# A change to a kernel

A Trainium2 kernel in Tile. Each change is traced through the code before it is run; then its result is given, and at the end why.

## The inputs

From the reference program:

~~~python
D_MODEL = 1024
BATCH = 1
SEQ = 1024
DEPTH = 1
CHUNK = 64
D_MIX = D_MODEL
ATTN_HEADS = 8
ATTN_KV_HEADS = 2
HEAD_DIM = 64
ATTN_GROUP = ATTN_HEADS // ATTN_KV_HEADS
WINDOW = 128
WIN_CHUNKS = WINDOW // CHUNK
BAND = (WIN_CHUNKS + 1) * CHUNK
D_ATTN = ATTN_HEADS * HEAD_DIM
D_KV = ATTN_KV_HEADS * HEAD_DIM
POOL_WINDOWS = (2, 4, 8, 16)
POOL_GROUPS = len(POOL_WINDOWS)
D_POOL = D_MIX - D_ATTN
POOL_GROUP_DIM = D_POOL // POOL_GROUPS
D_IN = D_ATTN + 2 * D_KV + D_POOL
REL_BUCKETS = 32
REL_MAX_DIST = 128
PEER_KEYS = 128
PEER_EXPERTS = PEER_KEYS * PEER_KEYS
PEER_HEADS = 8
PEER_TOPK = 16
PEER_QDIM = 256
PEER_HALF = PEER_QDIM // 2
PEER_TOKEN_BLOCK = 128
EPS = 1e-6
NEG_INF = -1e30
kernel_name = "hybrid_swa_pool_peer_block"
_drawn_inputs = setup_inputs
def setup_inputs(seed: int = 0) -> dict:
    key = jax.random.key(seed)
    ks = jax.random.split(key, 15)
    n = jax.random.normal
    L = DEPTH
    return {
        "x": n(ks[0], (BATCH, SEQ, D_MODEL), jnp.float32),
        "norm1_g": 1.0 + 0.02 * n(ks[1], (L, D_MODEL), jnp.float32),
        "w_in": n(ks[2], (L, D_MODEL, D_IN), jnp.float32) * D_MODEL ** -0.5,
        "q_norm_g": 1.0 + 0.02 * n(ks[3], (L, HEAD_DIM), jnp.float32),
        "k_norm_g": 1.0 + 0.02 * n(ks[4], (L, HEAD_DIM), jnp.float32),
        "attn_sinks": 0.5 * n(ks[5], (L, ATTN_HEADS), jnp.float32),
        "rel_bias": 0.5 * n(ks[6], (REL_BUCKETS, ATTN_HEADS), jnp.float32),
        "pool_w": n(ks[7], (L, POOL_GROUPS, POOL_GROUP_DIM, POOL_GROUP_DIM), jnp.float32) * POOL_GROUP_DIM ** -0.5,
        "pool_scale": 1.0 + 0.02 * n(ks[8], (L, D_POOL), jnp.float32),
        "w_out": n(ks[9], (L, D_MIX, D_MODEL), jnp.float32) * D_MIX ** -0.5,
        "norm2_g": 1.0 + 0.02 * n(ks[10], (L, D_MODEL), jnp.float32),
        "peer_wq": n(ks[11], (L, D_MODEL, PEER_HEADS * PEER_QDIM), jnp.float32) * D_MODEL ** -0.5,
        "peer_subkeys": n(ks[12], (L, PEER_HEADS, 2, PEER_KEYS, PEER_HALF), jnp.float32) * PEER_HALF ** -0.5,
        "peer_u": n(ks[13], (L, PEER_EXPERTS, D_MODEL), jnp.float32) * D_MODEL ** -0.5,
        "peer_v": n(ks[14], (L, PEER_EXPERTS, D_MODEL), jnp.float32) * (PEER_HEADS * PEER_TOPK) ** -0.5,
    }
def setup_inputs(seed=0):
    import zlib
    import numpy as np
    out = dict(_drawn_inputs(seed))
    spreads = {}
    factors = {'norm1_g': 4.596,
     'q_norm_g': 8.0,
     'k_norm_g': 8.0,
     'attn_sinks': 8.0,
     'pool_scale': 15.73,
     'norm2_g': 64.0,
     'rel_bias': 4.738}
    for name, (base, spread) in spreads.items():
        noise = np.random.default_rng([zlib.crc32(name.encode()), seed]).standard_normal(out[name].shape)
        drawn = base * np.exp(spread * noise) if base else spread * noise
        out[name] = __import__('jax').numpy.asarray(drawn.astype(out[name].dtype))
    for name, factor in factors.items():
        out[name] = (out[name] * factor).astype(out[name].dtype)
    return out
~~~

## The kernel

This version passes the check below. Lines that stand in the diff are not repeated here, as marked.

~~~python
from contextlib import ExitStack
import numpy as np
import concourse.bass as bass
# ... lines 4 to 9 stand in the diff
AF = mybir.ActivationFunctionType
OP = mybir.AluOpType
AX = mybir.AxisListType
T, D, P = 1024, 1024, 128
NT = T // P
DC = D // P
HEADS, HD = 8, 64
WINDOWS = (2, 4, 8, 16)
KEYS, PH, TOPK = 128, 8, 16
NEXP = KEYS * KEYS
# ... lines 20 to 29 stand in the diff
    edges = np.array([8, 12, 16, 23, 32, 46, 64, 91])
    large = 7 + (n[:, None] >= edges[None, :]).sum(1)
    bucket = np.where(rel > 0, 16, 0) + np.where(n < 8, n, np.minimum(large, 15))
    hot = (np.arange(32)[:, None] == bucket[None, :]).astype(np.float32)
    t = np.arange(P)
    band = np.zeros((P, 3, 4, P), np.float32)
    for g, w in enumerate(WINDOWS):
        lag = t[None, :] - t[:, None]
        here = (lag >= 0) & (lag < w)
        band[:, 0, g] = here / np.float32(w)
        band[:, 1, g] = ((lag + P) < w) / np.float32(w)
        band[:, 2, g] = here / np.minimum(t + 1, w).astype(np.float32)[None, :]
        for b in (0, 2):
            band[:, b, g] -= np.eye(P, dtype=np.float32)
    iot = np.broadcast_to(np.arange(16, dtype=np.float32)[:, None], (16, 16)).reshape(1, 256)
    return {
        "hot": hot,
# ... lines 47 to 76 stand in the diff
    kg = const("kg", [P, HD], a["k_g"])
    late = {}
    def late_consts():
        late["band"] = const("band", [P, 3, 4, P], a["band"].rearrange("p (a g t) -> p a g t", a=3, g=4))
        late["poolw"] = const("poolw", [P, 4, P], a["pool_w"].rearrange("g c d -> c g d"))
# ... lines 82 to 108 stand in the diff
                                                     ap=[[RW, P], [1, 256]]))
# ... lines 110 to 132 stand in the diff
        V.tensor_tensor(qn.rearrange("p (h d) -> p h d", d=HD), yq.rearrange("p (h d) -> p h d", d=HD),
                        rq[:, 0:8, None].to_broadcast([P, 8, HD]), op=OP.mult)
        kn = W.tile([P, 128], F32, name="kn")
        k3 = kn.rearrange("p (h d) -> p h d", d=HD)
        V.tensor_tensor(k3, ykv[:, :128].rearrange("p (h d) -> p h d", d=HD),
                        rq[:, 8:10, None].to_broadcast([P, 2, HD]), op=OP.mult)
        V.tensor_tensor(k3, k3, gqk[:, None, :].to_broadcast([P, 2, HD]), op=OP.mult)
        yield
        p = ps()
        for g in range(4):
            E.transpose(p[:, g * P:(g + 1) * P], qn[:, g * P:(g + 1) * P], ident)
        qT = W.tile([P, 4, P], F32, name="w2", bufs=6)
        S.activation(qT.rearrange("p g t -> p (g t)"), p, AF.Copy)
        p = ps()
        E.transpose(p[:, :P], kn, ident)
# ... lines 148 to 154 stand in the diff
        kTs = (carry.get("kT"), kT)
        vs = (carry.get("ykv"), ykv)
        for gp in range(2):
            for j in range(2):
                p = ps().rearrange("p (g k) -> p g k", g=2)
                for g in range(2):
                    for b in blks:
                        E.matmul(p[:, g, b * P:(b + 1) * P], qT[j * 64:(j + 1) * 64, 2 * gp + g, :],
                                 kTs[b][j * 64:(j + 1) * 64, :], start=True, stop=True)
                V.scalar_tensor_tensor(prob[:, j, 2 * gp:2 * gp + 2, c0:], p[:, :, c0:], 0.125,
# ... lines 165 to 177 stand in the diff
            S.activation(pr[:, h, :], pr[:, h, :], AF.Exp, bias=neg[:, h:h + 1], accum_out=den[:, h:h + 1])
        yield
        yield
        V.tensor_tensor(den[:, :8], den[:, :8], den[:, 8:16], op=OP.add)
# ... lines 182 to 188 stand in the diff
                for g in range(4):
# ... lines 190 to 199 stand in the diff
        ypp = carry.get("yp")
        for g in range(4):
            E.matmul(pd[:, g * P:(g + 1) * P], yp[:, g * P:(g + 1) * P], band[:, 2 if i == 0 else 0, g, :],
                     start=True, stop=(i == 0))
            if i:
                E.matmul(pd[:, g * P:(g + 1) * P], ypp[96:128, g * P:(g + 1) * P], band[96:128, 1, g, :],
                         start=False, stop=True)
        dT = W.tile([P, 512], F32, name="w2", bufs=6)
        S.activation(dT, pd, AF.Copy)
        yield
        pg = ps()
        for g in range(4):
            E.matmul(pg[:, g * P:(g + 1) * P], poolw[:, g, :], dT[:, g * P:(g + 1) * P], start=True, stop=True)
        for g in range(4):
            S.activation(cT[:, 4 + g, :], pg[:, g * P:(g + 1) * P], AF.Copy, scale=pscale[:, g:g + 1])
# ... lines 215 to 220 stand in the diff
        V.tensor_tensor(cand[:, :, :64].rearrange("p h (a b) -> p h a b", a=4),
                        v4[:, :, 0, 0:4, None].to_broadcast([P, PH, 4, 16]),
                        v4[:, :, 1, None, :].to_broadcast([P, PH, 4, 16]), op=OP.add)
        V.tensor_tensor(cand[:, :, 64:].rearrange("p h (a b) -> p h a b", a=12),
                        v4[:, :, 0, 4:, None].to_broadcast([P, PH, 12, 4]),
                        v4[:, :, 1, None, 0:4].to_broadcast([P, PH, 12, 4]), op=OP.add)
        ixf = W.tile([P, PH, 2, 16], F16, name="ixf", bufs=1)
        V.tensor_copy(ixf.rearrange("p h s j -> p (h s j)"), ix.rearrange("p a j -> p (a j)"))
        yield
        best = W.tile([P, PH, 16], F32, name="best", bufs=1)
        pos = W.tile([P, PH, 16], U32, name="pos", bufs=1)
        for h in range(PH):
            top16(cand[:, h, :], best[:, h, :], pos[:, h, :], CW)
            if h % 2:
                yield
        flat = lambda t: t.rearrange("p h r -> p (h r)")
        sh = W.tile([P, 2, 128], U32, name="sh", bufs=1)
        V.tensor_scalar(sh[:, 0, :], flat(pos), 4, None, op0=OP.logical_shift_right)
# ... lines 239 to 256 stand in the diff
                V.tensor_tensor(hit[:, :, :n, :], hit[:, :, :n, :], hit[:, :, n:2 * n, :], op=OP.add)
# ... lines 258 to 431 stand in the diff
    g = {k: np.asarray(v) for k, v in inputs.items()}
    cc = np.ascontiguousarray
    x = g["x"][0]
    order = [h for q in range(4) for h in (q, q + 4)]
    w_in = g["w_in"][0]
    w_q = w_in[:, :512].reshape(D, HEADS, HD)[:, order].reshape(D, 512)
# ... lines 438 to 443 stand in the diff
        "g1": cc(g["norm1_g"][0].reshape(DC, P).T),
        "w_in": cc(np.concatenate([w_q, w_in[:, 512:]], axis=1)),
        "q_g": rep(g["q_norm_g"][0]),
        "k_g": rep(g["k_norm_g"][0]),
        "sinks": rep(g["attn_sinks"][0]),
        "rel_bias": cc(g["rel_bias"]),
        "pool_w": cc(g["pool_w"][0]),
        "pool_scale": cc(g["pool_scale"][0].reshape(4, P).T),
        "w_out": cc(np.concatenate([w_oa, w_out[512:]], axis=0)),
# ... lines 453 to 460 stand in the diff
    a = {k: nc.dram_tensor(k, v.shape, mybir.dt.from_np(v.dtype), kind="ExternalInput").ap()
         for k, v in arrays.items()}
    a["out"] = nc.dram_tensor("out", (T, D), F32, kind="ExternalOutput").ap()
    with tile.TileContext(nc) as tc, ExitStack() as ctx:
        body(tc, ctx, a)
    r = _run(nc, [arrays], core_ids=[0])
    return r.results[0]["out"].reshape(1, T, D)
~~~

## The check

Each version is built for the chip and then run in the instruction-level simulator with its race detector on. The run must end, and the outputs must be finite and agree with the reference within bounds. A version can fail by a data race, a semaphore race, a deadlock, NaN or inf, wrong values, a read of memory that it has not written, or a refusal by the build. The simulator fills memory that was never written with NaN and refuses most reads of bytes that still belong to an earlier tile. Tile gives a tile its slot at its first write; tiles of one tag take their slots in the order in which the code first writes them, while other ready work may be reordered; a deadlock over slots is found when the kernel is built.

## Change 1, to the kernel above

~~~diff
--- before.py
+++ after.py
@@ -4,6 +4,8 @@
 import concourse.tile as tile
 from concourse import mybir
 F32 = mybir.dt.float32
+F32R = mybir.dt.float32r
+BF16 = mybir.dt.bfloat16
 F16 = mybir.dt.float16
 I32 = mybir.dt.int32
 U32 = mybir.dt.uint32
@@ -20,10 +22,20 @@
 EPS = 1e-6
 NEG = -1e30
 LOW = -3.0e38
+COUNTS = (60, 110, 53)
+EARLY = 0.8
 RW = 384
 CW = 112
 GROUP = 2
+GATHERED = (0, 6, 7)
+DENSE = (1, 2, 3, 4, 5)
+ND = len(DENSE)
+DT = ND * P
+NH = DT // 2
 GBUFS = 5
+CHUNK = 4
+TCH = 32
+NTC = DT // TCH
 def shape_consts():
     rel = np.arange(RW) - 255
     n = np.abs(rel)
@@ -47,30 +59,100 @@
         "band": band.reshape(P, 3 * 4 * P),
         "ident": np.eye(P, dtype=np.float32),
         "iot": np.ascontiguousarray(np.broadcast_to(iot, (P, 256))),
+        "iote": np.ascontiguousarray(np.broadcast_to(
+            np.arange(P, dtype=np.float32)[None, :, None], (P, P, 8))).reshape(P, P * 8),
     }
 def body(tc, ctx, a):
     nc = tc.nc
     DR = ctx.enter_context(tc.tile_pool(name="dram", bufs=1, space=bass.MemoryType.DRAM))
     C = ctx.enter_context(tc.tile_pool(name="consts", bufs=1))
     G = ctx.enter_context(tc.tile_pool(name="gather", bufs=GBUFS))
+    PS = ctx.enter_context(tc.tile_pool(name="psum", bufs=1, space=bass.MemoryType.PSUM))
+    V, S, E, Q = nc.vector, nc.scalar, nc.tensor, nc.gpsimd
+    pools = {}
+    def ps():
+        return PS.tile([P, 512], F32, name="ps", bufs=6)
+    x1d = DR.tile([T, D], F32, name="x1d")
+    h2d = DR.tile([T, D], F32, name="h2d")
+    h2Td = DR.tile([ND, P, D], F32, name="h2Td")
+    gd = DR.tile([KEYS // CHUNK, P, NTC, CHUNK, TCH], F32, name="gd")
+    EX = {}
+    out = a["out"]
+    gathers = [(i, s, k) for i in GATHERED for s in range(2) for k in range(128)]
+    tabs = (a["u"], a["v"])
+    st = {"issued": 0, "done": 0, "credit": 0.0}
+    rows = {}
+    def issue(upto):
+        while st["issued"] < min(upto, len(gathers)):
+            i, s, k = gathers[st["issued"]]
+            if i not in EX:
+                return
+            r = G.tile([P, D], F32, name="row")
+            Q.indirect_dma_start(out=r, out_offset=None, in_=tabs[s],
+                                 in_offset=bass.IndirectOffsetOnAxis(ap=EX[i][0][:, k:k + 1], axis=0))
+            rows[st["issued"]] = r
+            st["issued"] += 1
+    def gather_step():
+        n = st["done"]
+        if n >= len(gathers) or gathers[n][0] not in EX:
+            return False
+        i, s, k = gathers[n]
+        if k == 0:
+            tmp = G.tile([P, D], F32, name="row")
+            nc.sync.dma_start(tmp, (x1d if s else h2d)[i * P:(i + 1) * P, :])
+            st["vec"] = PS.tile([P, D], F32, name="vec")
+            S.activation(st["vec"], tmp, AF.Copy)
+            if s == 0:
+                st["act"] = G.tile([P, P], F32, name="act", bufs=2)
+        issue(n + GBUFS - 1)
+        r = rows.pop(n)
+        vec = st["vec"]
+        if s == 0:
+            V.scalar_tensor_tensor(r, r, 1.0, vec, op0=OP.mult, op1=OP.mult, accum_out=st["act"][:, k:k + 1])
+            if k == P - 1:
+                gl = G.tile([P, P], F32, name="act", bufs=2)
+                S.activation(gl, st["act"], AF.Gelu)
+                V.tensor_tensor(gl, gl, EX[i][1], op=OP.mult)
+                st["gl"] = gl
+        else:
+            V.scalar_tensor_tensor(vec, r, st["gl"][:, k:k + 1], vec, op0=OP.mult, op1=OP.add)
+            if k == P - 1:
+                o = G.tile([P, D], F32, name="row")
+                S.activation(o, vec, AF.Copy)
+                nc.sync.dma_start(out[i * P:(i + 1) * P, :], o)
+        st["done"] += 1
+        return True
+    def flow(x):
+        st["credit"] += x
+        while st["credit"] >= 1:
+            st["credit"] -= 1
+            if not gather_step():
+                st["credit"] = 0.0
+    with ExitStack() as c1:
+        front(tc, c1, a, locals())
+    with ExitStack() as c2:
+        back(tc, c2, a, locals())
+    while gather_step():
+        pass
+def front(tc, ctx, a, env):
+    nc = tc.nc
+    C, PS, DR, EX, ps, flow = (env[k] for k in ("C", "PS", "DR", "EX", "ps", "flow"))
+    x1d, h2d, h2Td, gd = (env[k] for k in ("x1d", "h2d", "h2Td", "gd"))
+    V, S, E, Q = nc.vector, nc.scalar, nc.tensor, nc.gpsimd
     W = ctx.enter_context(tc.tile_pool(name="work", bufs=2))
-    PS = ctx.enter_context(tc.tile_pool(name="psum", bufs=8, space=bass.MemoryType.PSUM))
-    ctx.enter_context(tc.manual_schedule())
-    V, S, E, Q = nc.vector, nc.scalar, nc.tensor, nc.gpsimd
-    def ps():
-        return PS.tile([P, 512], F32, name="ps")
-    def const(name, shape, src, dt=F32, eng=None):
-        t = C.tile(shape, dt, name=name)
-        (eng or nc.sync).dma_start(t, src)
+    def const(name, shape, src, dt=F32):
+        t = W.tile(shape, dt, name=name, bufs=1)
+        nc.sync.dma_start(t, src)
         return t
-    def wload(src, name="w"):
-        t = W.tile([P, DC, 512], F32, name="w")
+    def wload(src, name):
         n = src.shape[1]
+        t = W.tile([P, DC, 256], F32, name=name, bufs=2)
         nc.sync.dma_start(t[:, :, :n], src.rearrange("(c p) n -> p c n", p=P))
         return t
+    def wchunks(src):
+        return [src[:, c:c + 256] for c in range(0, src.shape[1], 256)]
     ident = const("ident", [P, P], a["ident"])
     g1c = const("g1c", [P, DC], a["g1"])
-    hot = const("hot", [32, RW], a["hot"])
     relb = const("relb", [32, HEADS], a["rel_bias"])
     sinkb = const("sinkb", [P, HEADS], a["sinks"])
     qg = const("qg", [P, HD], a["q_g"])
@@ -82,27 +164,32 @@
         late["pscale"] = const("pscale", [P, 4], a["pool_scale"])
         late["g2b"] = const("g2b", [P, D], a["g2"])
         late["skT"] = const("skT", [P, 2 * PH, KEYS], a["skT"].rearrange("h d n -> d h n"))
-        late["iotf"] = const("iotf", [P, 256], a["iot"])
-        t = C.tile([P, 256], F16, name="iot")
-        V.tensor_copy(t, late["iotf"])
-        late["iot"] = t
-    half = C.tile([P, 16], F32, name="half")
+        f = W.tile([P, D], F32, name="h2", bufs=1)
+        nc.sync.dma_start(f[:, :256], a["iot"])
+        late["iot"] = W.tile([P, 256], F16, name="iot", bufs=1)
+        V.tensor_copy(late["iot"], f[:, :256])
+        f = W.tile([P, D], F32, name="h2", bufs=1)
+        nc.sync.dma_start(f, a["iote"])
+        late["iote"] = W.tile([P, P, 8], BF16, name="iote", bufs=1)
+        V.tensor_copy(late["iote"].rearrange("p e t -> p (e t)"), f)
+    half = W.tile([P, 16], F32, name="half", bufs=1)
     V.memset(half, -0.5)
-    gqk = C.tile([P, HD], F32, name="gqk")
+    gqk = W.tile([P, HD], F32, name="gqk", bufs=1)
     V.tensor_mul(gqk, qg, kg)
-    bias = C.tile([P, HEADS, 256], F32, name="bias")
+    bias = W.tile([P, HEADS, 256], F32, name="bias", bufs=1)
     def make_bias():
-        rep = W.tile([P, D], F32, name="junk", bufs=1)[0:32, :].rearrange("p (h n) -> p h n", h=HEADS)
+        rep = W.tile([P, 2048], F32, name="prob", bufs=1)[0:32, :D].rearrange("p (h n) -> p h n", h=HEADS)
         for h in range(HEADS):
             V.tensor_copy(rep[:, h, :], relb[:, h:h + 1].to_broadcast([32, P]))
+        hot = W.tile([P, 512], F32, name="w2", bufs=6)
+        nc.sync.dma_start(hot[0:32, :RW], a["hot"])
         skew = DR.tile([HEADS, P * (RW + 1)], F32, name="skew")
         for h in range(HEADS):
             p = ps()
-            E.matmul(p[:, :RW], rep[:, h, :], hot, start=True, stop=True)
+            E.matmul(p[:, :RW], rep[:, h, :], hot[0:32, :RW], start=True, stop=True)
             tr = W.tile([P, 512], F32, name="w2", bufs=6)
             S.activation(tr[:, :RW], p[:, :RW], AF.Copy)
-            nc.sync.dma_start(
-                skew[h].rearrange("(p c) -> p c", c=RW + 1)[:, :RW], tr[:, :RW])
+            nc.sync.dma_start(skew[h].rearrange("(p c) -> p c", c=RW + 1)[:, :RW], tr[:, :RW])
         for h in range(HEADS):
             src = skew[h]
             nc.sync.dma_start(bias[:, h, :], bass.AP(tensor=src.tensor, offset=src.offset + 127,
@@ -110,23 +197,19 @@
         V.memset(bias[0:64, :, 192:256], NEG)
         V.memset(bias[64:128, :, 0:64], NEG)
     def rpow(ss, n, scale):
-        r = W.tile([P, 16], F32, name="rs", bufs=8)
+        r = W.tile([P, 16], F32, name="rs", bufs=10)
         V.tensor_scalar(r[:, :n], ss, scale, EPS, op0=OP.mult, op1=OP.add)
-        r2 = W.tile([P, 16], F32, name="rs", bufs=8)
+        r2 = W.tile([P, 16], F32, name="rs", bufs=10)
         Q.tensor_tensor(r2[:, :n], r[:, :n], half[:, :n], op=OP.pow)
         return r2
-    x_nat = a["x"]
-    h2d = DR.tile([T, D], F32, name="h2d")
-    x1d = DR.tile([T, D], F32, name="x1d")
     carry = {}
-    EX = {}
-    def attn(i, rstd, yq, ykv, yp, xt):
-        sq = W.tile([P, D], F32, name="junk", bufs=1)[:, :640]
+    def attn(i, yq, ykv, yp):
+        sq = W.tile([P, 2048], F32, name="prob", bufs=1)
         S.activation(sq[:, :512], yq, AF.Square)
-        S.activation(sq[:, 512:], ykv[:, :128], AF.Square)
-        yield
-        ss = W.tile([P, 16], F32, name="rs", bufs=8)
-        V.tensor_reduce(ss[:, :10], sq.rearrange("p (h d) -> p h d", d=HD), AX.X, OP.add)
+        S.activation(sq[:, 512:640], ykv[:, :128], AF.Square)
+        yield
+        ss = W.tile([P, 16], F32, name="rs", bufs=10)
+        V.tensor_reduce(ss[:, :10], sq[:, :640].rearrange("p (h d) -> p h d", d=HD), AX.X, OP.add)
         rq = rpow(ss[:, :10], 10, 1.0 / HD)
         yield
         qn = W.tile([P, 512], F32, name="w2", bufs=6)
@@ -148,7 +231,7 @@
         kT = W.tile([P, P], F32, name="kT", bufs=3)
         S.activation(kT, p[:, :P], AF.Copy)
         yield
-        prob = W.tile([P, 2, 4, 256], F32, name="prob", bufs=1)
+        prob = W.tile([P, 2048], F32, name="prob", bufs=1).rearrange("p (j g k) -> p j g k", j=2, g=4)
         b4 = bias.rearrange("p (j g) k -> p j g k", j=2)
         c0 = 128 if i == 0 else 0
         blks = (1,) if i == 0 else (0, 1)
@@ -165,13 +248,13 @@
                                        b4[:, j, 2 * gp:2 * gp + 2, c0:], op0=OP.mult, op1=OP.add)
                 yield
         pr = prob.rearrange("p j g k -> p (j g) k")[:, :, c0:]
-        mx = W.tile([P, 16], F32, name="rs", bufs=8)
+        mx = W.tile([P, 16], F32, name="rs", bufs=10)
         V.tensor_reduce(mx[:, :8], pr, AX.X, OP.max)
         V.tensor_tensor(mx[:, :8], mx[:, :8], sinkb, op=OP.max)
-        neg = W.tile([P, 16], F32, name="rs", bufs=8)
+        neg = W.tile([P, 16], F32, name="rs", bufs=10)
         V.tensor_scalar(neg[:, :8], mx[:, :8], -1.0, None, op0=OP.mult)
         V.tensor_tensor(neg[:, 8:16], sinkb, mx[:, :8], op=OP.subtract)
-        den = W.tile([P, 16], F32, name="rs", bufs=8)
+        den = W.tile([P, 16], F32, name="rs", bufs=10)
         yield
         S.activation(den[:, 8:16], neg[:, 8:16], AF.Exp)
         for h in range(8):
@@ -182,7 +265,7 @@
         V.reciprocal(den[:, :8], den[:, :8])
         V.tensor_tensor(pr, pr, den[:, :8, None].to_broadcast([P, 8, 256 - c0]), op=OP.mult)
         yield
-        po = ps()
+        pTs = {}
         for j in range(2):
             for b in blks:
                 p = ps()
@@ -190,10 +273,14 @@
                     E.transpose(p[:, g * P:(g + 1) * P], prob[:, j, g, b * P:(b + 1) * P], ident)
                 pT = W.tile([P, 512], F32, name="w2", bufs=6)
                 S.activation(pT, p, AF.Copy)
-                E.matmul(po[j * 64:(j + 1) * 64, :], vs[b][:, 128 + j * 64:128 + (j + 1) * 64], pT,
+                pTs[j, b] = pT
+                yield
+        po = ps()
+        for j in range(2):
+            for b in blks:
+                E.matmul(po[j * 64:(j + 1) * 64, :], vs[b][:, 128 + j * 64:128 + (j + 1) * 64], pTs[j, b],
                          start=(b == blks[0]), stop=(b == 1))
-                yield
-        cT = W.tile([P, DC, P], F32, name="cT", bufs=GROUP)
+        cT = W.tile([P, DC, P], F32, name="T8", bufs=2)
         S.activation(cT[:, 0:4, :].rearrange("p g t -> p (g t)"), po, AF.Copy)
         band, poolw, pscale = late["band"], late["poolw"], late["pscale"]
         pd = ps()
@@ -215,6 +302,88 @@
         carry["kT"], carry["ykv"], carry["yp"] = kT, ykv, yp
         carry["cT", i] = cT
         yield
+    def stage1(tiles):
+        xs, xts, rs = {}, {}, {}
+        for i in tiles:
+            xs[i] = W.tile([P, D], F32, name="x", bufs=GROUP)
+            nc.sync.dma_start(xs[i], a["x"][i * P:(i + 1) * P, :])
+            xts[i] = W.tile([P, DC, P], F32, name="T8", bufs=2)
+            nc.sync.dma_start(xts[i], a["xT"].rearrange("(c p) t -> p c t", p=P)[:, :, i * P:(i + 1) * P])
+        wi = wchunks(a["w_in"])
+        wt = [wload(wi[0], "w1"), wload(wi[1], "w1")]
+        for i in tiles:
+            junk = W.tile([P, 2048], F32, name="prob", bufs=1)[:, :D]
+            ss = W.tile([P, 16], F32, name="rs", bufs=10)
+            S.activation(junk, xs[i], AF.Square, accum_out=ss[:, :1])
+            for d in range(DC):
+                S.activation(xts[i][:, d, :], xts[i][:, d, :], AF.Copy, scale=g1c[:, d:d + 1])
+            r = rpow(ss[:, :1], 1, 1.0 / D)
+            rs[i] = W.tile([P, 1], F32, name="rstd", bufs=2 * GROUP)
+            V.tensor_copy(rs[i], r[:, :1])
+            yield
+        if tiles[0] == 0:
+            make_bias()
+            late_consts()
+        Y = {i: (W.tile([P, 512], F32, name="yq", bufs=GROUP), W.tile([P, 256], F32, name="ykv", bufs=GROUP + 1),
+                 W.tile([P, 512], F32, name="yp", bufs=GROUP + 1)) for i in tiles}
+        where = ((0, 0), (0, 256), (1, 0), (2, 0), (2, 256))
+        for c in range(5):
+            w = wt.pop(0)
+            for i in tiles:
+                p = ps()
+                for d in range(DC):
+                    E.matmul(p[:, :256], xts[i][:, d, :], w[:, d, :], start=(d == 0), stop=(d == DC - 1))
+                b, o = where[c]
+                S.activation(Y[i][b][:, o:o + 256], p[:, :256], AF.Copy, scale=rs[i])
+                yield
+            if c + 2 < 5:
+                wt.append(wload(wi[c + 2], "w1"))
+        wo = wchunks(a["w_out"])
+        wt = [wload(wo[0], "w1"), wload(wo[1], "w1")]
+        for i in tiles:
+            yield from attn(i, *Y[i])
+        cTs = {i: carry.pop(("cT", i)) for i in tiles}
+        for c in range(4):
+            w = wt.pop(0)
+            for i in tiles:
+                p = ps()
+                for k in range(DC):
+                    E.matmul(p[:, :256], cTs[i][:, k, :], w[:, k, :], start=(k == 0), stop=(k == DC - 1))
+                yield
+                V.tensor_tensor(xs[i][:, c * 256:(c + 1) * 256], p[:, :256], xs[i][:, c * 256:(c + 1) * 256],
+                                op=OP.add)
+            if c + 2 < 4:
+                wt.append(wload(wo[c + 2], "w1"))
+        for m, i in enumerate(tiles):
+            nc.sync.dma_start(x1d[i * P:(i + 1) * P, :], xs[i])
+            junk = W.tile([P, 2048], F32, name="prob", bufs=1)[:, :D]
+            ss = W.tile([P, 16], F32, name="rs", bufs=10)
+            S.activation(junk, xs[i], AF.Square, accum_out=ss[:, :1])
+            yield
+            r = rpow(ss[:, :1], 1, 1.0 / D)
+            yield
+            h2 = W.tile([P, D], F32, name="h2", bufs=1)
+            V.scalar_tensor_tensor(h2, xs[i], r[:, 0:1], late["g2b"], op0=OP.mult, op1=OP.mult)
+            if i in GATHERED:
+                nc.sync.dma_start(h2d[i * P:(i + 1) * P, :], h2)
+            yield
+            h2T = W.tile([P, DC, P], F32, name="h2T", bufs=2)
+            for hf in range(2):
+                p = ps()
+                for d in range(4):
+                    E.transpose(p[:, d * P:(d + 1) * P], h2[:, (hf * 4 + d) * P:(hf * 4 + d + 1) * P], ident)
+                S.activation(h2T[:, hf * 4:hf * 4 + 4, :], p.rearrange("p (d t) -> p d t", d=4), AF.Copy)
+            if i in DENSE:
+                nc.sync.dma_start(h2Td[DENSE.index(i)], h2T.rearrange("p c t -> p (c t)"))
+            carry["h2T", i] = h2T
+            yield
+    def top16(src, val, ind, n):
+        V.max(val[:, 0:8], src)
+        V.max_index(ind[:, 0:8], val[:, 0:8], src)
+        rest = W.tile([P, 128], F32, name="rest", bufs=2)
+        V.match_replace(rest[:, :n], val[:, 0:8], src, LOW)
+        V.max(val[:, 8:16], rest[:, :n])
+        V.max_index(ind[:, 8:16], val[:, 8:16], rest[:, :n])
     def topk(i, vv, ix):
         v4 = vv.rearrange("p (h s) j -> p h s j", s=2)
         cand = W.tile([P, PH, CW], F32, name="cand", bufs=1)
@@ -239,18 +408,17 @@
         V.tensor_scalar(sh[:, 1, :], flat(pos), 2, None, op0=OP.logical_shift_right)
         ij = W.tile([P, 2, 128], F16, name="ij", bufs=1)
         V.scalar_tensor_tensor(ij[:, 0, :], sh[:, 1, :], -12.0, sh[:, 0, :], op0=OP.add, op1=OP.max)
-        st = W.tile([P, 128], F32, name="st", bufs=1)
-        V.tensor_scalar(st, ij[:, 0, :], 4.0, 48.0, op0=OP.mult, op1=OP.add)
-        V.scalar_tensor_tensor(st, ij[:, 0, :], 16.0, st, op0=OP.mult, op1=OP.min)
-        V.tensor_tensor(ij[:, 1, :], flat(pos), st, op=OP.subtract)
-        yield
-        iot = late["iot"]
-        e12 = W.tile([P, 2, 128], F16, name="e12", bufs=1)
+        tm = W.tile([P, 128], F32, name="tm", bufs=1)
+        V.tensor_scalar(tm, ij[:, 0, :], 4.0, 48.0, op0=OP.mult, op1=OP.add)
+        V.scalar_tensor_tensor(tm, ij[:, 0, :], 16.0, tm, op0=OP.mult, op1=OP.min)
+        V.tensor_tensor(ij[:, 1, :], flat(pos), tm, op=OP.subtract)
+        yield
+        e12 = W.tile([P, 2, 128], F32, name="e12", bufs=1)
         for s in range(2):
             hit = W.tile([P, PH, 16, 16], F16, name="hit", bufs=1)
             sel = ij[:, s, :].rearrange("p (h r) -> p h r", h=PH)
             V.tensor_tensor(hit, sel[:, :, None, :].to_broadcast([P, PH, 16, 16]),
-                            iot.rearrange("p (i r) -> p i r", i=16)[:, None, :, :].to_broadcast([P, PH, 16, 16]),
+                            late["iot"].rearrange("p (i r) -> p i r", i=16)[:, None, :, :].to_broadcast([P, PH, 16, 16]),
                             op=OP.is_equal)
             V.tensor_tensor(hit, hit, ixf[:, :, s, :, None].to_broadcast([P, PH, 16, 16]), op=OP.mult)
             for n in (8, 4, 2):
@@ -258,174 +426,227 @@
             V.tensor_tensor(e12[:, s, :].rearrange("p (h r) -> p h r", h=PH), hit[:, :, 0, :], hit[:, :, 1, :],
                             op=OP.add)
             yield
-        idx = W.tile([P, 128], I32, name="idx", bufs=NT)
-        V.scalar_tensor_tensor(idx, e12[:, 0, :], float(KEYS), e12[:, 1, :], op0=OP.mult, op1=OP.add)
-        gate = W.tile([P, PH, 16], F32, name="gate", bufs=NT)
+        keep = i in GATHERED
+        gate = (C if keep else W).tile([P, PH, 16], F32, name=f"gate{i}" if keep else "gate", bufs=1)
         V.tensor_tensor(gate, best, best[:, :, 0:1].to_broadcast([P, PH, 16]), op=OP.subtract)
+        if keep:
+            idx = C.tile([P, 128], I32, name=f"idx{i}", bufs=1)
+            V.scalar_tensor_tensor(idx, e12[:, 1, :], float(KEYS), e12[:, 0, :], op0=OP.mult, op1=OP.add)
         yield
         S.activation(gate, gate, AF.Exp)
         yield
-        sm = W.tile([P, 16], F32, name="rs", bufs=8)
+        sm = W.tile([P, 16], F32, name="rs2", bufs=2)
         V.tensor_reduce(sm[:, :8], gate, AX.X, OP.add)
         V.reciprocal(sm[:, :8], sm[:, :8])
         V.tensor_tensor(gate, gate, sm[:, :8, None].to_broadcast([P, PH, 16]), op=OP.mult)
-        EX[i] = (idx, gate.rearrange("p h r -> p (h r)"))
-        yield
-    def top16(src, val, ind, n):
-        V.max(val[:, 0:8], src)
-        V.max_index(ind[:, 0:8], val[:, 0:8], src)
-        rest = W.tile([P, 128], F32, name="rest", bufs=2)
-        V.match_replace(rest[:, :n], val[:, 0:8], src, LOW)
-        V.max(val[:, 8:16], rest[:, :n])
-        V.max_index(ind[:, 8:16], val[:, 8:16], rest[:, :n])
-    def phase_a(tiles):
-        n = len(tiles)
-        xs, xts, rs = {}, {}, {}
-        for i in tiles:
-            xs[i] = W.tile([P, D], F32, name="x", bufs=GROUP)
-            nc.sync.dma_start(xs[i], x_nat[i * P:(i + 1) * P, :])
-            xts[i] = W.tile([P, DC, P], F32, name="xT", bufs=GROUP)
-            nc.sync.dma_start(xts[i], a["xT"].rearrange("(c p) t -> p c t", p=P)[:, :, i * P:(i + 1) * P])
-        wts = {}
-        wts[0] = wload(a["w_in"][:, 0:512])
-        for i in tiles:
-            junk = W.tile([P, D], F32, name="junk", bufs=1)
-            ss = W.tile([P, 16], F32, name="rs", bufs=8)
-            S.activation(junk, xs[i], AF.Square, accum_out=ss[:, :1])
-            r = rpow(ss[:, :1], 1, 1.0 / D)
-            rs[i] = W.tile([P, 1], F32, name="rstd", bufs=2 * GROUP)
-            V.tensor_copy(rs[i], r[:, :1])
-            yield
-        if tiles[0] == 0:
-            make_bias()
-            late_consts()
-        Y = {i: [None] * 3 for i in tiles}
-        names = ("yq", "ykv", "yp")
-        widths = (512, 256, 512)
-        starts = (0, 512, 768)
-        for c in range(3):
-            w = wts[c]
-            if c < 2:
-                wts[c + 1] = wload(a["w_in"][:, starts[c + 1]:starts[c + 1] + widths[c + 1]])
-            for d in range(DC):
-                V.tensor_scalar(w[:, d, :widths[c]], w[:, d, :widths[c]], g1c[:, d:d + 1], None, op0=OP.mult)
-                if d % 2:
-                    yield
-            for i in tiles:
-                p = ps()
-                for d in range(DC):
-                    E.matmul(p[:, :widths[c]], xts[i][:, d, :], w[:, d, :widths[c]], start=(d == 0), stop=(d == DC - 1))
-                y = W.tile([P, widths[c]], F32, name=names[c], bufs=GROUP + (c > 0))
-                S.activation(y, p[:, :widths[c]], AF.Copy, scale=rs[i])
-                Y[i][c] = y
-                yield
-        wo = [wload(a["w_out"][:, 0:512]), wload(a["w_out"][:, 512:])]
-        for i in tiles:
-            yield from attn(i, rs[i], *Y[i], xs[i])
-        for i in tiles:
-            cT = carry.pop(("cT", i))
-            for hf in range(2):
-                p = ps()
-                for k in range(DC):
-                    E.matmul(p, cT[:, k, :], wo[hf][:, k, :], start=(k == 0), stop=(k == DC - 1))
-                yield
-                V.tensor_tensor(xs[i][:, hf * 512:(hf + 1) * 512], p, xs[i][:, hf * 512:(hf + 1) * 512], op=OP.add)
-            nc.sync.dma_start(x1d[i * P:(i + 1) * P, :], xs[i])
-            yield
-        h2T = W.tile([P, DC, GROUP * P], F32, name="h2T", bufs=1)
-        wq = {0: wload(a["wq"][:, 0:512]), 1: wload(a["wq"][:, 512:1024])}
-        for m, i in enumerate(tiles):
-            junk = W.tile([P, D], F32, name="junk", bufs=1)
-            ss = W.tile([P, 16], F32, name="rs", bufs=8)
-            S.activation(junk, xs[i], AF.Square, accum_out=ss[:, :1])
-            yield
-            r = rpow(ss[:, :1], 1, 1.0 / D)
-            yield
-            h2 = W.tile([P, D], F32, name="h2", bufs=1)
-            V.scalar_tensor_tensor(h2, xs[i], r[:, 0:1], late["g2b"], op0=OP.mult, op1=OP.mult)
-            nc.sync.dma_start(h2d[i * P:(i + 1) * P, :], h2)
-            yield
-            for hf in range(2):
-                p = ps()
-                for d in range(4):
-                    E.transpose(p[:, d * P:(d + 1) * P], h2[:, (hf * 4 + d) * P:(hf * 4 + d + 1) * P], ident)
-                S.activation(h2T[:, hf * 4:hf * 4 + 4, m * P:(m + 1) * P], p.rearrange("p (d t) -> p d t", d=4), AF.Copy)
-            yield
+        if keep:
+            EX[i] = (idx, gate.rearrange("p h r -> p (h r)"))
+        else:
+            p = ps()
+            for s in range(2):
+                E.transpose(p[:, s * P:(s + 1) * P], e12[:, s, :], ident)
+            E.transpose(p[:, 2 * P:3 * P], gate.rearrange("p h r -> p (h r)"), ident)
+            ekT = W.tile([P, 2, P], BF16, name="ekT", bufs=3)
+            S.activation(ekT.rearrange("p s t -> p (s t)"), p[:, :2 * P], AF.Copy)
+            gT = W.tile([P, P], F32, name="gT", bufs=3)
+            S.activation(gT, p[:, 2 * P:3 * P], AF.Copy)
+            carry["G", i] = (ekT, gT)
+        yield
+    def stage2(tiles):
+        wqs = wchunks(a["wq"])
+        wt = [wload(wqs[0], "wb"), wload(wqs[1], "wb")]
         vv = {i: W.tile([P, 2 * PH, 16], F32, name="vv", bufs=GROUP) for i in tiles}
         ix = {i: W.tile([P, 2 * PH, 16], U32, name="ix", bufs=GROUP) for i in tiles}
-        for c in range(4):
-            qT = W.tile([P, 4, GROUP * P], F32, name="qT2", bufs=1)
-            w = wq[c]
-            for u in range(4):
-                p = ps()
-                for d in range(DC):
-                    E.matmul(p[:, :n * P], w[:, d, u * P:(u + 1) * P], h2T[:, d, :n * P],
-                             start=(d == 0), stop=(d == DC - 1))
-                S.activation(qT[:, u, :n * P], p[:, :n * P], AF.Copy)
-                yield
-            if c + 2 < 4:
-                wq[c + 2] = wload(a["wq"][:, (c + 2) * 512:(c + 3) * 512])
+        for c in range(8):
+            qT = W.tile([P, 2, GROUP, P], F32, name="s2", bufs=3)
+            w = wt.pop(0)
+            p = ps()
+            for u in range(2):
+                for m, i in enumerate(tiles):
+                    for d in range(DC):
+                        E.matmul(p[:, (u * 2 + m) * P:(u * 2 + m + 1) * P], w[:, d, u * P:(u + 1) * P],
+                                 carry["h2T", i][:, d, :], start=(d == 0), stop=(d == DC - 1))
+            S.activation(qT.rearrange("p u m t -> p (u m t)"), p, AF.Copy)
+            if c + 2 < 8:
+                wt.append(wload(wqs[c + 2], "wb"))
+            yield
+            p = ps()
             for m, i in enumerate(tiles):
-                p = ps()
-                for u in range(4):
-                    E.matmul(p[:, u * KEYS:(u + 1) * KEYS], qT[:, u, m * P:(m + 1) * P],
-                             late["skT"][:, c * 4 + u, :], start=True, stop=True)
-                sc = W.tile([P, 4, KEYS], F32, name="sc", bufs=2)
-                S.activation(sc.rearrange("p u n -> p (u n)"), p, AF.Copy)
-                yield
-                for u in range(4):
-                    top16(sc[:, u, :], vv[i][:, c * 4 + u, :], ix[i][:, c * 4 + u, :], KEYS)
+                for u in range(2):
+                    E.matmul(p[:, (m * 2 + u) * KEYS:(m * 2 + u + 1) * KEYS], qT[:, u, m, :],
+                             late["skT"][:, c * 2 + u, :], start=True, stop=True)
+            sc = W.tile([P, 512], F32, name="s2", bufs=3)
+            S.activation(sc, p, AF.Copy)
+            yield
+            for m, i in enumerate(tiles):
+                for u in range(2):
+                    top16(sc[:, (m * 2 + u) * KEYS:(m * 2 + u + 1) * KEYS], vv[i][:, c * 2 + u, :],
+                          ix[i][:, c * 2 + u, :], KEYS)
                     yield
         for i in tiles:
             yield from topk(i, vv[i], ix[i])
-    out = a["out"]
-    gathers = [(i, s, k) for i in range(NT) for s in range(2) for k in range(128)]
-    rows = {}
-    state = {"n": 0}
-    tabs = (a["u"], a["v"])
-    def issue(upto):
-        while state["n"] < min(upto, len(gathers)):
-            i, s, k = gathers[state["n"]]
-            r = G.tile([P, D], F32, name="row")
-            Q.indirect_dma_start(out=r, out_offset=None, in_=tabs[s],
-                                 in_offset=bass.IndirectOffsetOnAxis(ap=EX[i][0][:, k:k + 1], axis=0))
-            rows[state["n"]] = r
-            state["n"] += 1
+    def gates(i):
+        j = DENSE.index(i)
+        ekT, gT = carry["G", i]
+        for q in range(P // TCH):
+            sg = W.tile([P, KEYS, TCH], F32, name="stage", bufs=1)
+            for r in range(TCH // 8):
+                t0 = q * TCH + r * 8
+                ob = []
+                for s in range(2):
+                    o = W.tile([P, P, 8], BF16, name=f"ob{s}", bufs=1)
+                    V.tensor_tensor(o, ekT[:, s, None, t0:t0 + 8].to_broadcast([P, P, 8]), late["iote"],
+                                    op=OP.is_equal)
+                    ob.append(o.rearrange("p e t -> p t e"))
+                yield
+                o1 = W.tile([P, 8, P], F32, name="of1", bufs=1)
+                S.activation(o1, ob[0], AF.Copy)
+                o2 = W.tile([P, 8, P], F32, name="of2", bufs=1)
+                V.tensor_tensor(o2, ob[1], gT[:, t0:t0 + 8, None].to_broadcast([P, 8, P]), op=OP.mult)
+                yield
+                for h in range(2):
+                    p = ps()
+                    for t in range(4):
+                        E.matmul(p[:, t * KEYS:(t + 1) * KEYS], o1[:, h * 4 + t, :], o2[:, h * 4 + t, :],
+                                 start=True, stop=True)
+                    S.activation(sg[:, :, r * 8 + h * 4:r * 8 + h * 4 + 4], p.rearrange("p (t e) -> p e t", t=4),
+                                 AF.Copy)
+                yield
+            nc.sync.dma_start(gd[:, :, j * (P // TCH) + q].rearrange("c p e t -> p c (e t)"),
+                              sg.rearrange("p (c e) t -> p c (e t)", e=CHUNK))
+            yield
+    def chain(gens):
+        for g in gens:
+            yield from g
+    def merge(parts, tick):
+        parts = [[g, n, 0] for g, n in parts]
+        total = max(n for _, n, _ in parts)
+        for s in range(total):
+            for part in parts:
+                while part[2] * total < (s + 1) * part[1]:
+                    part[2] += 1
+                    next(part[0], None)
+            flow(tick)
+        for part in parts:
+            for _ in part[0]:
+                pass
     groups = [list(range(g, g + GROUP)) for g in range(0, NT, GROUP)]
-    for _ in phase_a(groups[0]):
-        pass
-    steps = 256 * GROUP
-    gen = None
-    made = 0
-    for n, (i, s, k) in enumerate(gathers):
-        if n % steps == 0:
-            g = n // steps
-            gen = phase_a(groups[g + 1]) if g + 1 < len(groups) else iter(())
-            made = 0
-        pos = n % steps
-        while made < (pos + 1) * 150 // int(steps * 0.93) and next(gen, "end") != "end":
-            made += 1
-        if pos > int(steps * 0.96):
-            for _ in gen:
-                pass
-        if s == 0 and k == 0:
-            h2 = W.tile([P, D], F32, name="gh2", bufs=1)
-            nc.scalar.dma_start(h2, h2d[i * P:(i + 1) * P, :])
-            acc = W.tile([P, D], F32, name="acc", bufs=1)
-            nc.scalar.dma_start(acc, x1d[i * P:(i + 1) * P, :])
-            act = W.tile([P, 128], F32, name="act")
-        issue(n + GBUFS)
-        r = rows.pop(n)
-        if s == 0:
-            V.scalar_tensor_tensor(r, r, 1.0, h2, op0=OP.mult, op1=OP.mult, accum_out=act[:, k:k + 1])
-            if k == 127:
-                gl = W.tile([P, 128], F32, name="gl")
-                S.activation(gl, act, AF.Gelu)
-                V.tensor_tensor(gl, gl, EX[i][1], op=OP.mult)
-        else:
-            V.scalar_tensor_tensor(acc, r, gl[:, k:k + 1], acc, op0=OP.mult, op1=OP.add)
-            if k == 127:
-                nc.sync.dma_start(out[i * P:(i + 1) * P, :], acc)
+    n1, n2, ng = COUNTS
+    with tc.manual_schedule():
+        merge([(stage1(groups[0]), n1)], 0)
+        for k in range(len(groups)):
+            parts = [(stage2(groups[k]), n2)]
+            if k + 1 < len(groups):
+                parts.append((stage1(groups[k + 1]), n1))
+            if k:
+                ds = [i for i in groups[k - 1] if i in DENSE]
+                if ds:
+                    parts.append((chain([gates(i) for i in ds]), ng * len(ds)))
+            merge(parts, EARLY)
+def back(tc, ctx, a, env):
+    nc = tc.nc
+    PS, ps, flow, st, gathers = (env[k] for k in ("PS", "ps", "flow", "st", "gathers"))
+    x1d, h2Td, gd, out = (env[k] for k in ("x1d", "h2Td", "gd", "out"))
+    V, S, E, Q = nc.vector, nc.scalar, nc.tensor, nc.gpsimd
+    B = ctx.enter_context(tc.tile_pool(name="dense", bufs=1, reuse_waits="tile"))
+    ctx.enter_context(tc.manual_schedule())
+    NCH = KEYS // CHUNK
+    raw, us, vs, gts = {}, {}, {}, {}
+    def load(kind, b):
+        t = B.tile([P, D], F32, name="raw", bufs=3)
+        nc.sync.dma_start(t, (a["uT"][b].rearrange("p c e -> p (c e)") if kind == "u"
+                              else a["v"][b * KEYS:(b + 1) * KEYS, :]))
+        raw[kind, b] = t
+    def split(kind, b):
+        t = raw.pop((kind, b))
+        hi = B.tile([P, D], F32R, name=kind + "h", bufs=2 if kind == "u" else CHUNK)
+        lo = B.tile([P, D], F32R, name=kind + "l", bufs=2 if kind == "u" else CHUNK)
+        S.activation(hi, t, AF.Copy)
+        Q.tensor_tensor(lo, t, hi, op=OP.subtract)
+        (us if kind == "u" else vs)[b] = (hi, lo)
+    def gload(c):
+        g = B.tile([P, NTC, CHUNK, TCH], F32, name="g", bufs=2)
+        nc.sync.dma_start(g.rearrange("p n e t -> p (n e t)"), gd[c].rearrange("p n e t -> p (n e t)"))
+        gts[c] = g
+    hh = B.tile([P, DC, DT], F32R, name="hh")
+    hl = B.tile([P, DC, DT], F32R, name="hl")
+    acc = B.tile([P, ND, D], F32, name="acc")
+    for j in range(ND):
+        t = B.tile([P, D], F32, name="raw", bufs=3)
+        nc.sync.dma_start(t, h2Td[j])
+        t3 = t.rearrange("p (c n) -> p c n", c=DC)
+        S.activation(hh[:, :, j * P:(j + 1) * P], t3, AF.Copy)
+        V.tensor_tensor(hl[:, :, j * P:(j + 1) * P], t3, hh[:, :, j * P:(j + 1) * P], op=OP.subtract)
+    gload(0)
+    load("u", 0)
+    split("u", 0)
+    for j, i in enumerate(DENSE):
+        nc.sync.dma_start(acc[:, j, :], x1d[i * P:(i + 1) * P, :])
+    ws = {}
+    rate = (len(gathers) - st["done"]) / (KEYS * 12.0)
+    pace = lambda us_: flow(rate * us_)
+    def u_block(b):
+        if b + 1 < KEYS:
+            load("u", b + 1)
+        load("v", b)
+        uh, ul = (t.rearrange("p (c e) -> p c e", c=DC) for t in us.pop(b))
+        if b % CHUNK == 0 and b // CHUNK + 1 < NCH:
+            gload(b // CHUNK + 1)
+        pa = []
+        for n in range(2):
+            p = ps()
+            for k, (l, r) in enumerate(((uh, hh), (uh, hl), (ul, hh))):
+                for d in range(DC):
+                    E.matmul(p[:, :NH], l[:, d, :], r[:, d, n * NH:(n + 1) * NH],
+                             start=(k == 0 and d == 0), stop=(k == 2 and d == DC - 1))
+            pa.append(p)
+        pace(2)
+        if b + 1 < KEYS:
+            split("u", b + 1)
+        g = gts[b // CHUNK]
+        wr = B.tile([P, DT], F32, name="wr", bufs=2)
+        wh = B.tile([P, DT], F32R, name="wh", bufs=CHUNK + 1)
+        wl = B.tile([P, DT], F32R, name="wl", bufs=CHUNK + 1)
+        hn = NTC // 2
+        for n in range(2):
+            S.activation(pa[n][:, :NH], pa[n][:, :NH], AF.Gelu)
+        pace(1)
+        for n in range(2):
+            V.tensor_tensor(wr[:, n * NH:(n + 1) * NH].rearrange("p (n t) -> p n t", t=TCH),
+                            pa[n][:, :NH].rearrange("p (n t) -> p n t", t=TCH),
+                            g[:, n * hn:(n + 1) * hn, b % CHUNK, :], op=OP.mult)
+        if b % CHUNK or not b:
+            split("v", b)
+        S.activation(wh, wr, AF.Copy)
+        pace(3)
+        V.tensor_tensor(wl, wr, wh, op=OP.subtract)
+        ws[b] = (wh, wl)
+    def v_chunk(c):
+        blocks = range(c * CHUNK, (c + 1) * CHUNK)
+        for j in range(ND):
+            for hf in range(2):
+                p = ps()
+                for m, b in enumerate(blocks):
+                    wh, wl = ws[b]
+                    vh, vl = vs[b]
+                    for k, (l, r) in enumerate(((wh, vh), (wl, vh), (wh, vl))):
+                        E.matmul(p, l[:, j * P:(j + 1) * P], r[:, hf * 512:(hf + 1) * 512],
+                                 start=(m == 0 and k == 0), stop=(m == CHUNK - 1 and k == 2))
+                pace(2.4)
+                V.tensor_tensor(acc[:, j, hf * 512:(hf + 1) * 512], p, acc[:, j, hf * 512:(hf + 1) * 512], op=OP.add)
+        for b in blocks:
+            ws.pop(b)
+            vs.pop(b)
+        gts.pop(c)
+    for c in range(NCH):
+        for b in range(c * CHUNK, (c + 1) * CHUNK):
+            u_block(b)
+            if b % CHUNK == 0 and c:
+                v_chunk(c - 1)
+                split("v", b)
+    v_chunk(NCH - 1)
+    for j, i in enumerate(DENSE):
+        nc.sync.dma_start(out[i * P:(i + 1) * P, :], acc[:, j, :])
 def kernel(**inputs):
     import concourse.bacc as _bacc
     from concourse.bass_utils import run_bass_kernel_spmd as _run
@@ -438,6 +659,8 @@
     w_out = g["w_out"][0]
     w_oa = w_out[:512].reshape(HEADS, HD, D)[order].reshape(512, D)
     rep = lambda v: cc(np.broadcast_to(v.reshape(1, -1), (P, v.size)))
+    u4 = g["peer_u"][0].reshape(KEYS, KEYS, D)
+    v4 = g["peer_v"][0].reshape(KEYS, KEYS, D)
     arrays = {
         "x": cc(x),
         "xT": cc(x.T),
@@ -453,8 +676,9 @@
         "g2": rep(g["norm2_g"][0]),
         "wq": cc(g["peer_wq"][0]),
         "skT": cc(g["peer_subkeys"][0].reshape(2 * PH, KEYS, P).transpose(0, 2, 1)),
-        "u": cc(g["peer_u"][0]),
-        "v": cc(g["peer_v"][0]),
+        "u": cc(u4.transpose(1, 0, 2).reshape(NEXP, D)),
+        "v": cc(v4.transpose(1, 0, 2).reshape(NEXP, D)),
+        "uT": cc(u4.reshape(KEYS, KEYS, DC, P).transpose(1, 3, 2, 0)),
     }
     arrays.update(shape_consts())
     nc = _bacc.Bacc("TRN2", target_bir_lowering=False, num_devices=1)
~~~

### Trace

**Step 1. Hunks in order.**
- Constants and dtypes: GATHERED (0,6,7), DENSE (1..5), DT=640, NH=320, NTC=20, CHUNK=4, TCH=32. New constant "iote".
- `body`: DRAM tiles x1d, h2d, h2Td, gd. PSUM `ps` takes 6 bufs and `vec` is [P,1024] fp32. G holds `row` (5) and `act` (2). The gather routines move here.
- `front`: constants move into W; `prob`, `T8` and `h2` become shared tags; phase_a splits into stage1 and stage2; `gates` and `merge` are new.
- `topk`: e12 becomes fp32, the index order is swapped, and dense tiles get ekT and gT.
- `back`: dense expert matmuls on F32R hi/lo pairs, pool "dense".
- Host: u and v permuted, uT added.

**Step 2. PSUM and SBUF space.** `ps` takes 6 banks and `vec` 4096 B, which is 2 banks: 8 of 8.

W in bytes: ident 512, g1c/relb/sinkb 96, qg/kg 512, band 6144, poolw 2048, pscale 32 padded, g2b 4096, skT 8192, h2 4096, iot 512, iote 2048, half 64, gqk 256, bias 8192, which gives 36800. Then prob 8192, w2 12288, rs 640, kn 1024, kT 1536, T8 8192, x 8192, w1 16384, rstd 128 padded, yq 4096, ykv 3072, yp 6144, h2T 8192 bring it to 114880. Then rest 1024, cand 3584, ixf 512, best 512, pos 512, sh 1024, ij 512, tm 512, e12 1024, hit 4096, gate 512, rs2 128, ekT 1536, gT 1536, wb 16384, vv and ix 4096, s2 6144 bring it to 158528. Stage 16384, ob 4096, of1 and of2 8192 end at 187200.

C adds 3072 and G 21504: 211776. The Trainium skill gives about 208 KiB usable, so about 1,200 bytes remain. It fits narrowly.

`back`: raw 12288, u 16384, v 32768, g 20480, hh/hl 40960, acc 20480, wr 5120, wh/wl 25600 make 174080. With C and G that is 198656, which fits.

**Step 3. Gather slots.** Can `row` block itself? At n=0, tmp is written and consumed, then `issue(4)` makes rows 0..3: at most 5 tiles. In a middle step rows n..n+2 live and n+3 is issued. At n=511 (tile 6, s=1, k=127), rows 512..514 live and `o` is written; then tmp for tile 7; then row 515 is issued. A strict rotation would give row 515 the slot of row 512, still unread. Allocation from a free pool gives it the slot of `o` or tmp, whose accessors are all earlier in the code. The described allocator takes free slots, so the count of live tiles, at most 5, decides.

**Step 4. The same question in `make_bias`.** `hot` takes one of six `w2` slots, and eight `tr` tiles follow while the matmuls still read `hot[0:32, :RW]`. Rotation would stall at tr number 5. From a free pool, tr 5 reuses an earlier tr's slot once its skew DMA ends. It carries the same dependence on the allocator as step 3, and it closes the same way.

**Step 5. `vec` operands.** `V.scalar_tensor_tensor(vec, r, st["gl"]..., vec)` has one PSUM tensor input and one SBUF input, within the skill's limit of one. Its output is fp32. ACT fills `vec` from SBUF. GpSimd touches only r, t, hi, lo and rpow's tiles, all in SBUF.

**Step 6. Tiles shared across merged generators.** Does stage1(k+1) overwrite h2T while stage2(k) reads it? stage2 yields 6 per chunk, so its reads end by next 48 of 110. stage1 writes h2T after 2+10+36+8 yields plus three more, its 60th next, near s=109. Reads come first in the code.

ekT has three slots. In merge 2, tiles 2 and 3 live, tile 4 takes tile 1's slot, and tile 5 needs tile 2's. topk(5) writes ekT at stage2's 70th next, s=69. The gates part has then done ceil(69·106/110)=67 nexts, and gates(2) has 4·(4·3+1)=52 yields, so it has ended. The write of tile 5's ekT finds a free slot.

`T8`: xts are last read in the w_in loop, before the first cT. `prob`: junk, rep, sq and scores follow one another. `x`, w1, wb and s2 stay within their counts, and ykv and yp hold one carried tile plus two.

**Step 7. Gate layout.** ekT is [slot, s, t], and `is_equal` against iote gives one-hot [slot, e, t]; 0..127 are exact in bf16. The product of `o1` and `o2` gives p[e1, t, e2], copied to sg[e1, e2, t]. gd[c, e1, j·4+q, e, t] has e2=4c+e. `gload` and `g[:, n*hn:(n+1)*hn, b % CHUNK, :]` read block b=e2 with tokens in the order of hh. All 5·4 blocks are written for each c, so no g byte is unwritten. Experts repeated across heads sum their gates, which is linear.

**Step 8. Expert order.** uT is u4 transposed to (e2, d-in-chunk, chunk, e1), so `l[:, d, :]` yields activations on partition e1. v rows b·128+e1 match. The gather index is `e12[1]*128 + e12[0]`, in the order of the permuted u and v. All agree.

**Step 9. `back` slots.** At b=0: raw u1 and v0 are loaded, u1 and v0 split. At b=4: wh has five live (0..4), equal to CHUNK+1; v4 stays raw until v_chunk(0) has read v0..v3, then `split("v", b)` takes a freed slot. At b=127 no u load follows; v_chunk(31) reads 124..127. g(c+1) is loaded at b=4c, after g(c-1)'s last read in u_block(4c-1). `ps` holds at most two here.

**Step 10. Precision and accumulation.** hi and lo are written as F32R by ACT, DVE and GpSimd before the matmuls; the only dropped term is lo times lo. Groups in u_block and v_chunk run start to stop alone in their bank. `po` halves lie in different quadrants. In stage2 each of four column groups finishes before the next start. How F32R rounds, the Trainium skill does not say.

**Step 11. DRAM and finish.** h2d is written only for GATHERED, and only those are read. acc starts from x1d, as vec does for s=1. Pace totals 128·6+32·24=1536=KEYS·12, so almost all gathers end in `back`, and the closing `while gather_step()` takes any left.

**Step 12. Weighing.** No fault was followed to a failure. The residual risks are the margin of about 1,200 bytes, free-slot allocation at row 515 and `tr` 5, and builder rules for F32R. The riskiest new access is the ekT write for tile 5 over tile 2's slot, closed by `(chain([gates(i) for i in ds]), ng * len(ds))`, which paces gates(2) to an earlier end. The forecast is a pass.

Verdict before the run: it passes the check (chance of passing: 76 in 100).

### Result

The version passed the check.

## Why change 1 passed

A near version deadlocked:

~~~text
DeadlockException: Deadlock detected!
Tile vh_8831 (needed by I-8833, InstActivation from kernel.py::564) is waiting for a slot of tag 'vh' (without tag= or offset=, a tile's tag is its name) of pool 'dense' (bufs=4); all of that tag's slots are held by vh_8510, vh_8591, vh_8672, vh_8753.
Tile raw_9098 (needed by I-9099, InstDMACopy from kernel.py::557) is waiting for a slot of tag 'raw' (without tag= or offset=, a tile's tag is its name) of pool 'dense' (bufs=3); all of that tag's slots are held by raw_8761, raw_9022, raw_9024.
[cut]
~~~

From that version to this one:

~~~diff
--- before.py
+++ after.py
@@ -616,5 +616,6 @@
                             pa[n][:, :NH].rearrange("p (n t) -> p n t", t=TCH),
                             g[:, n * hn:(n + 1) * hn, b % CHUNK, :], op=OP.mult)
-        split("v", b)
+        if b % CHUNK or not b:
+            split("v", b)
         S.activation(wh, wr, AF.Copy)
         pace(3)
@@ -643,4 +644,5 @@
             if b % CHUNK == 0 and c:
                 v_chunk(c - 1)
+                split("v", b)
     v_chunk(NCH - 1)
     for j, i in enumerate(DENSE):
~~~

The tightest place is the `vh`/`vl` tags, with `CHUNK` = 4 slots. `v_chunk(0)` runs after `u_block(4)`, so v0 to v3 are still held when block 4 is written. `if b % CHUNK or not b:` skips the split inside `u_block(4)`, and `split("v", b)` after `v_chunk(c - 1)` makes v4's pair once the last code reads of v0 to v3 stand before it.

The near version split unconditionally in `u_block`. Its message says `vh_8831` waits while four `vh` tiles hold every slot, at the activation that writes `hi`. The rest of the cycle comes from the code and is likely b=4:
- ACT stops at that copy, ahead of `S.activation(wh, wr, AF.Copy)`.
- DVE stops at `V.tensor_tensor(wl, wr, wh, op=OP.subtract)`, ahead of the `acc` additions.
- `v_chunk(0)` needs ten PSUM tiles, `ps` has six, and only those additions free them.
- The matmuls therefore never finish with v0 to v3.

The `raw` wait is likely a consequence: v4's raw tile and later loads pile up behind the same copy. Deciding rule: slot holding, from the message; engine order, from the code under `manual_schedule`.

On a chip. No chip run of this version is shown, and a pass in the simulator leaves that open.

The trace in hindsight. The forecast was right. Step 9 decided it: v4 "stays raw until v_chunk(0) has read v0..v3", though it did not follow the ACT, DVE and PE chain behind that.

Step 11 is false in "almost all gathers end in `back`". With `EARLY` = 0.8, tile 0's 256 gathers and about 41 of tile 6's run in `front`: about 297 of 768. The closing loop still covers any remainder.

Step 5 is false in "GpSimd touches only": the indirect DMA also reads `EX[i][0]`, in SBUF, so its conclusion stands.

Step 9's "`ps` holds at most two here" holds only in code order: with ten tiles in `v_chunk`, PE may run ahead of the additions until all six slots are taken, as in the near version's likely cycle.

Step 12 ranked the `ekT` write as riskiest; the near version points to `vh`. The pass settles for the checker the margin of about 1,200 bytes, row 515, `tr` 5 and the F32R builder rules. Steps 3 and 4 rested on free-slot allocation, which the message's wording supports.

To carry over. When a software-pipelined loop delays the consumer past the next producer, count a tag's slots at the first write of the next chunk, and check whether the stalled write stands ahead, on its engine, of work the delayed consumer needs.
